# Starting the first two output-projection tiles of the second block beside the end of its grouped-query attention

A Trainium2 kernel in raw Bass, reviewed for correctness before it was run.

## The reference

~~~python
import jax, jax.numpy as jnp
from jax import lax
import numpy as np
import math
D_MODEL = 1024
BATCH = 1
SEQ = 1024
DEPTH = 1
GRID_W = 64
EPS = 1e-6
D_MIX = D_MODEL
NA_HEAD_DIM = 64
NA_WIDTH = D_MIX // 2
NA_HEADS = NA_WIDTH // NA_HEAD_DIM
NA_KH = 8
NA_KW = 16
DN_HEAD_DIM = 128
DN_WIDTH = D_MIX - NA_WIDTH
DN_HEADS = DN_WIDTH // DN_HEAD_DIM
DN_CONV = 5
DN_CHUNK = 64
IN_SIZES = (NA_WIDTH,) * 4 + (DN_WIDTH,) * 4 + (DN_HEADS,) * 4
D_IN = sum(IN_SIZES)
def _rmsnorm(x, w):
    xf = x.astype(jnp.float32)
    y = xf * lax.rsqrt(jnp.mean(xf * xf, axis=-1, keepdims=True) + EPS) * w.astype(jnp.float32)
    return y.astype(x.dtype)
def _l2norm(t):
    return t * lax.rsqrt(jnp.sum(t * t, axis=-1, keepdims=True) + EPS)
def _split_proj(p):
    offsets = [int(o) for o in np.cumsum(IN_SIZES)[:-1]]
    return jnp.split(p, offsets, axis=-1)
def _neighbourhood_attention(q, k, v, rpb):
    B, L, H, Dh = q.shape
    rows = L // GRID_W
    kh = min(NA_KH, rows)
    to_grid = lambda t: t.reshape(B, rows, GRID_W, H, Dh).transpose(0, 3, 1, 2, 4)
    qg, kg, vg = to_grid(q), to_grid(k), to_grid(v)
    cols = np.arange(GRID_W)
    cs = np.clip(cols - NA_KW // 2, 0, GRID_W - NA_KW)
    col_idx = cs[:, None] + np.arange(NA_KW)[None, :]
    col_bias = rpb[:, :, col_idx - cols[:, None] + NA_KW - 1]
    scale = Dh ** -0.5
    def row_fn(r):
        rs = jnp.clip(r - kh // 2, 0, rows - kh)
        q_r = lax.dynamic_index_in_dim(qg, r, axis=2, keepdims=False)
        k_sel = jnp.take(lax.dynamic_slice_in_dim(kg, rs, kh, axis=2), col_idx, axis=3)
        v_sel = jnp.take(lax.dynamic_slice_in_dim(vg, rs, kh, axis=2), col_idx, axis=3)
        dr = rs + jnp.arange(kh) - r + NA_KH - 1
        bias = jnp.take(col_bias, dr, axis=1).transpose(0, 2, 1, 3)
        s = jnp.einsum('bhwd,bhiwjd->bhwij', q_r, k_sel).astype(jnp.float32) * scale + bias.astype(jnp.float32)
        p = jax.nn.softmax(s.reshape(B, H, GRID_W, kh * NA_KW), axis=-1).reshape(s.shape).astype(v.dtype)
        return jnp.einsum('bhwij,bhiwjd->bhwd', p, v_sel)
    o = lax.map(row_fn, jnp.arange(rows))
    return o.transpose(1, 0, 3, 2, 4).reshape(B, L, H * Dh)
def _centred_depthwise_conv(x, w):
    c = x.shape[-1]
    return lax.conv_general_dilated(
        x, w[:, None, :].astype(x.dtype), window_strides=(1,),
        padding=[(DN_CONV // 2, DN_CONV // 2)],
        dimension_numbers=('NWC', 'WIO', 'NWC'), feature_group_count=c)
def _gated_delta_chunked(q, k, v, g, beta):
    B, H, L, Dk = q.shape
    Dv = v.shape[-1]
    C = DN_CHUNK
    N = L // C
    q = q * (Dk ** -0.5)
    ch = lambda t: t.reshape((B, H, N, C) + t.shape[3:])
    q, k, v, g, beta = ch(q), ch(k), ch(v), ch(g), ch(beta)
    g = jnp.cumsum(g, axis=-1)
    tri = np.tril(np.ones((C, C), dtype=bool))
    strict = np.tril(np.ones((C, C), dtype=bool), -1)
    diff = g[..., :, None] - g[..., None, :]
    decay = jnp.where(tri, jnp.exp(jnp.where(tri, diff, 0.0)), 0.0)
    kb = k * beta[..., None]
    a_mat = jnp.where(strict, jnp.einsum('bhncd,bhnsd->bhncs', kb, k) * decay, 0.0) + jnp.eye(C, dtype=jnp.float32)
    rhs = jnp.concatenate([v * beta[..., None], kb * jnp.exp(g)[..., None]], axis=-1)
    sol = lax.linalg.triangular_solve(a_mat, rhs, left_side=True, lower=True, unit_diagonal=True)
    u, w = sol[..., :Dv], sol[..., Dv:]
    intra = jnp.einsum('bhncd,bhnsd->bhncs', q, k) * decay
    def step(S, inp):
        q_c, k_c, u_c, w_c, g_c, a_c = inp
        v_new = u_c - jnp.einsum('bhcd,bhde->bhce', w_c, S)
        o = jnp.einsum('bhcd,bhde->bhce', q_c * jnp.exp(g_c)[..., None], S) + jnp.einsum('bhcs,bhse->bhce', a_c, v_new)
        g_last = g_c[..., -1]
        S = S * jnp.exp(g_last)[..., None, None] + jnp.einsum(
            'bhcd,bhce->bhde', k_c * jnp.exp(g_last[..., None] - g_c)[..., None], v_new)
        return S, o
    xs = tuple(jnp.moveaxis(t, 2, 0) for t in (q, k, u, w, g, intra))
    S0 = jnp.zeros((B, H, Dk, Dv), jnp.float32)
    _, o = lax.scan(step, S0, xs)
    return jnp.moveaxis(o, 0, 2).reshape(B, H, L, Dv)
def _layer(x, norm_w, w_in, qk_gain_q, qk_gain_k, rpb, conv_w, a_log, dt_bias, dn_norm_w, w_out):
    B, L, _ = x.shape
    h = _rmsnorm(x, norm_w)
    proj = jnp.einsum('bld,de->ble', h, w_in)
    aq, ak, av, az, dq, dk, dv, dz, b_f, a_f, b_b, a_b = _split_proj(proj)
    heads = lambda t, n: t.reshape(B, L, n, -1)
    aq = _rmsnorm(heads(aq, NA_HEADS), qk_gain_q)
    ak = _rmsnorm(heads(ak, NA_HEADS), qk_gain_k)
    attn = _neighbourhood_attention(aq, ak, heads(av, NA_HEADS), rpb) * jax.nn.silu(az)
    qkv = jax.nn.silu(_centred_depthwise_conv(jnp.concatenate([dq, dk, dv], axis=-1), conv_w))
    dq, dk, dv = jnp.split(qkv, 3, axis=-1)
    to_bhld = lambda t: heads(t, DN_HEADS).astype(jnp.float32).transpose(0, 2, 1, 3)
    dq, dk, dv = _l2norm(to_bhld(dq)), _l2norm(to_bhld(dk)), to_bhld(dv)
    def gates(b, a, d):
        beta = jax.nn.sigmoid(b.astype(jnp.float32))
        g = -jnp.exp(a_log[d].astype(jnp.float32)) * jax.nn.softplus(a.astype(jnp.float32) + dt_bias[d].astype(jnp.float32))
        return g.transpose(0, 2, 1), beta.transpose(0, 2, 1)
    g_f, beta_f = gates(b_f, a_f, 0)
    g_b, beta_b = gates(b_b, a_b, 1)
    flip = lambda t: jnp.flip(t, axis=2)
    o_f = _gated_delta_chunked(dq, dk, dv, g_f, beta_f)
    o_b = flip(_gated_delta_chunked(flip(dq), flip(dk), flip(dv), flip(g_b), flip(beta_b)))
    o = (o_f + o_b).transpose(0, 2, 1, 3)
    o = o * lax.rsqrt(jnp.mean(o * o, axis=-1, keepdims=True) + EPS) * dn_norm_w.astype(jnp.float32)
    o = o * jax.nn.silu(heads(dz, DN_HEADS).astype(jnp.float32))
    delta = o.reshape(B, L, DN_WIDTH).astype(x.dtype)
    y = jnp.einsum('ble,ed->bld', jnp.concatenate([attn, delta], axis=-1), w_out)
    return x + y
def first_inputs(seed: int = 0) -> dict:
    key = jax.random.key(seed)
    ks = jax.random.split(key, 12)
    f32 = jnp.float32
    x = jax.random.normal(ks[0], (BATCH, SEQ, D_MODEL), f32)
    norm_w = 1.0 + 0.02 * jax.random.normal(ks[1], (DEPTH, D_MODEL), f32)
    w_in = jax.random.normal(ks[2], (DEPTH, D_MODEL, D_IN), f32) * D_MODEL ** -0.5
    qk_gain_q = 1.0 + 0.02 * jax.random.normal(ks[3], (DEPTH, NA_HEAD_DIM), f32)
    qk_gain_k = 1.0 + 0.02 * jax.random.normal(ks[4], (DEPTH, NA_HEAD_DIM), f32)
    rpb = 0.02 * jax.random.normal(ks[5], (DEPTH, NA_HEADS, 2 * NA_KH - 1, 2 * NA_KW - 1), f32)
    conv_w = jax.random.normal(ks[6], (DEPTH, DN_CONV, 3 * DN_WIDTH), f32) * DN_CONV ** -0.5
    a_log = jnp.log(jax.random.uniform(ks[7], (DEPTH, 2, DN_HEADS), f32, 1.0, 16.0))
    u = jax.random.uniform(ks[8], (DEPTH, 2, DN_HEADS), f32)
    dt = jnp.exp(u * (jnp.log(0.1) - jnp.log(0.001)) + jnp.log(0.001))
    dt_bias = dt + jnp.log(-jnp.expm1(-dt))
    dn_norm_w = 1.0 + 0.02 * jax.random.normal(ks[9], (DEPTH, DN_HEAD_DIM), f32)
    w_out = jax.random.normal(ks[10], (DEPTH, D_MIX, D_MODEL), f32) * D_MIX ** -0.5
    return {'x': x, 'norm_w': norm_w, 'w_in': w_in, 'qk_gain_q': qk_gain_q, 'qk_gain_k': qk_gain_k,
            'rpb': rpb, 'conv_w': conv_w, 'a_log': a_log, 'dt_bias': dt_bias,
            'dn_norm_w': dn_norm_w, 'w_out': w_out}
def first_block(x, norm_w, w_in, qk_gain_q, qk_gain_k, rpb, conv_w, a_log, dt_bias, dn_norm_w, w_out):
    for l in range(DEPTH):
        x = _layer(x, norm_w[l], w_in[l], qk_gain_q[l], qk_gain_k[l], rpb[l], conv_w[l],
                   a_log[l], dt_bias[l], dn_norm_w[l], w_out[l])
    return x
MIX_WIDTH = D_MODEL
FNET_WIDTH = MIX_WIDTH // 2
FNET_GROUPS = 4
FNET_GROUP_DIM = FNET_WIDTH // FNET_GROUPS
HEAD_DIM = 64
N_Q_HEADS = (MIX_WIDTH - FNET_WIDTH) // HEAD_DIM
N_KV_HEADS = 2
GQA_GROUP = N_Q_HEADS // N_KV_HEADS
ATTN_WIDTH = N_Q_HEADS * HEAD_DIM
KV_WIDTH = N_KV_HEADS * HEAD_DIM
IN_WIDTH = FNET_WIDTH + ATTN_WIDTH + 2 * KV_WIDTH
D_FF = 2752
AXIS_DIM = HEAD_DIM // 2
ROPE_THETA = 10000.0
Q_BLOCK = 128
def rms_norm(x, g):
    xf = x.astype(jnp.float32)
    y = xf * lax.rsqrt(jnp.mean(xf * xf, axis=-1, keepdims=True) + EPS)
    return (y * g.astype(jnp.float32)).astype(x.dtype)
def swiglu(h, w_gate, w_up, w_down):
    return (jax.nn.silu(h @ w_gate) * (h @ w_up)) @ w_down
def axial_rope_tables(seq):
    rows = seq // GRID_W
    row_idx = jnp.repeat(jnp.arange(rows, dtype=jnp.float32), GRID_W)
    col_idx = jnp.tile(jnp.arange(GRID_W, dtype=jnp.float32), rows)
    inv_freq = ROPE_THETA ** (-jnp.arange(0, AXIS_DIM, 2, dtype=jnp.float32) / AXIS_DIM)
    ang_r = row_idx[:, None] * inv_freq[None, :]
    ang_c = col_idx[:, None] * inv_freq[None, :]
    return jnp.cos(ang_r), jnp.sin(ang_r), jnp.cos(ang_c), jnp.sin(ang_c)
def rotate(x, cos, sin):
    half = x.shape[-1] // 2
    x1, x2 = x[..., :half], x[..., half:]
    c = cos[None, :, None, :].astype(x.dtype)
    s = sin[None, :, None, :].astype(x.dtype)
    return jnp.concatenate([x1 * c - x2 * s, x1 * s + x2 * c], axis=-1)
def apply_axial_rope(x, tables):
    cr, sr, cc, sc = tables
    return jnp.concatenate([rotate(x[..., :AXIS_DIM], cr, sr),
                            rotate(x[..., AXIS_DIM:], cc, sc)], axis=-1)
def fourier_mixer(hf, fnet_w, fnet_b):
    b, s, _ = hf.shape
    g = hf.reshape(b, s, FNET_GROUPS, FNET_GROUP_DIM).astype(jnp.float32)
    mixed = jnp.real(jnp.fft.fft2(g, axes=(1, 3), norm="ortho")).astype(hf.dtype)
    out = jnp.einsum('bsgc,gcd->bsgd', mixed, fnet_w) + fnet_b[None, None]
    return out.reshape(b, s, FNET_WIDTH)
def gqa_attention(q, k, v, q_norm, k_norm):
    b, s, _ = q.shape
    q = rms_norm(q.reshape(b, s, N_Q_HEADS, HEAD_DIM), q_norm)
    k = rms_norm(k.reshape(b, s, N_KV_HEADS, HEAD_DIM), k_norm)
    v = v.reshape(b, s, N_KV_HEADS, HEAD_DIM)
    tables = axial_rope_tables(s)
    q = apply_axial_rope(q, tables)
    k = apply_axial_rope(k, tables)
    scale = 1.0 / math.sqrt(HEAD_DIM)
    n_blocks = s // Q_BLOCK
    qb = q.reshape(b, n_blocks, Q_BLOCK, N_KV_HEADS, GQA_GROUP, HEAD_DIM)
    qb = jnp.moveaxis(qb, 1, 0)
    def attend_block(q_blk):
        scores = jnp.einsum('bqhgd,bkhd->bhgqk', q_blk, k).astype(jnp.float32) * scale
        p = jax.nn.softmax(scores, axis=-1).astype(v.dtype)
        return jnp.einsum('bhgqk,bkhd->bqhgd', p, v)
    o = lax.map(attend_block, qb)
    o = jnp.moveaxis(o, 0, 1)
    return o.reshape(b, s, ATTN_WIDTH)
def second_inputs(seed: int = 0) -> dict:
    key = jax.random.key(seed)
    ks = jax.random.split(key, 20)
    D, F = D_MODEL, D_FF
    nrm = lambda k, shape, fan_in: jax.random.normal(k, shape, jnp.float32) * fan_in ** -0.5
    gain = lambda k, n: 1.0 + 0.05 * jax.random.normal(k, (n,), jnp.float32)
    return {
        "x": jax.random.normal(ks[0], (BATCH, SEQ, D), jnp.float32),
        "ffn1_norm": gain(ks[1], D),
        "ffn1_w_gate": nrm(ks[2], (D, F), D),
        "ffn1_w_up": nrm(ks[3], (D, F), D),
        "ffn1_w_down": nrm(ks[4], (F, D), F),
        "mix_norm": gain(ks[5], D),
        "w_in": nrm(ks[6], (D, IN_WIDTH), D),
        "fnet_w": nrm(ks[7], (FNET_GROUPS, FNET_GROUP_DIM, FNET_GROUP_DIM), FNET_GROUP_DIM),
        "fnet_b": 0.02 * jax.random.normal(ks[8], (FNET_GROUPS, FNET_GROUP_DIM), jnp.float32),
        "q_norm": gain(ks[9], HEAD_DIM),
        "k_norm": gain(ks[10], HEAD_DIM),
        "w_out": nrm(ks[11], (MIX_WIDTH, D), MIX_WIDTH),
        "ffn2_norm": gain(ks[12], D),
        "ffn2_w_gate": nrm(ks[13], (D, F), D),
        "ffn2_w_up": nrm(ks[14], (D, F), D),
        "ffn2_w_down": nrm(ks[15], (F, D), F),
        "final_norm": gain(ks[16], D),
    }
def second_block(x, ffn1_norm, ffn1_w_gate, ffn1_w_up, ffn1_w_down, mix_norm, w_in,
              fnet_w, fnet_b, q_norm, k_norm, w_out, ffn2_norm, ffn2_w_gate,
              ffn2_w_up, ffn2_w_down, final_norm):
    for _ in range(DEPTH):
        x = x + 0.5 * swiglu(rms_norm(x, ffn1_norm), ffn1_w_gate, ffn1_w_up, ffn1_w_down)
        h = rms_norm(x, mix_norm)
        u = h @ w_in
        o0 = FNET_WIDTH
        o1 = o0 + ATTN_WIDTH
        o2 = o1 + KV_WIDTH
        f_out = fourier_mixer(u[..., :o0], fnet_w, fnet_b)
        a_out = gqa_attention(u[..., o0:o1], u[..., o1:o2], u[..., o2:], q_norm, k_norm)
        x = x + jnp.concatenate([f_out, a_out], axis=-1) @ w_out
        x = x + 0.5 * swiglu(rms_norm(x, ffn2_norm), ffn2_w_gate, ffn2_w_up, ffn2_w_down)
    return rms_norm(x, final_norm)
def setup_inputs(seed=0):
    out = dict(first_inputs(seed))
    for name, value in second_inputs(seed + 1).items():
        if name != "x":
            out[name + "_2"] = value
    return out
def reference(
    x, norm_w, w_in, qk_gain_q, qk_gain_k, rpb, conv_w, a_log, dt_bias, dn_norm_w, w_out,
    ffn1_norm_2, ffn1_w_gate_2, ffn1_w_up_2, ffn1_w_down_2, mix_norm_2, w_in_2, fnet_w_2,
    fnet_b_2, q_norm_2, k_norm_2, w_out_2, ffn2_norm_2, ffn2_w_gate_2, ffn2_w_up_2,
    ffn2_w_down_2, final_norm_2,
):
    x = first_block(
        x, norm_w, w_in, qk_gain_q, qk_gain_k, rpb, conv_w, a_log, dt_bias, dn_norm_w, w_out,
    )
    return second_block(
        x, ffn1_norm_2, ffn1_w_gate_2, ffn1_w_up_2, ffn1_w_down_2, mix_norm_2, w_in_2, fnet_w_2,
        fnet_b_2, q_norm_2, k_norm_2, w_out_2, ffn2_norm_2, ffn2_w_gate_2, ffn2_w_up_2,
        ffn2_w_down_2, final_norm_2,
    )
_drawn_inputs = setup_inputs
def setup_inputs(seed=0):
    import zlib
    import numpy as np
    out = dict(_drawn_inputs(seed))
    spreads = {}
    factors = {'norm_w': 4.018,
     'qk_gain_q': 8.0,
     'qk_gain_k': 8.0,
     'rpb': 24.357,
     'dn_norm_w': 6.159,
     'ffn1_norm_2': 2.84,
     'mix_norm_2': 2.731,
     'fnet_b_2': 40.096,
     'q_norm_2': 8.0,
     'k_norm_2': 8.0,
     'ffn2_norm_2': 10.456}
    for name, (base, spread) in spreads.items():
        noise = np.random.default_rng([zlib.crc32(name.encode()), seed]).standard_normal(out[name].shape)
        drawn = base * np.exp(spread * noise) if base else spread * noise
        out[name] = __import__('jax').numpy.asarray(drawn.astype(out[name].dtype))
    for name, factor in factors.items():
        out[name] = (out[name] * factor).astype(out[name].dtype)
    return out
~~~

## The kernel before

This version passed the check below.

Parts that the change does not touch are left out, as marked.

~~~python
import itertools
import numpy as np
from contextlib import ExitStack
L = 1024
D = 1024
KC = D // 128
FF = 2752
FT = 22
GROUPS = [4, 4, 4, 4, 3, 3]
EPS = 1e-6
N_INPROJ = 33
NEG = -1.0e30
IN_ORDER = [32]
for _c, _rows in enumerate([(12, 24, 16, 0, 4, 8, 20, 28), (24, 16, 0, 4, 8, 20, 12, 28), (24, 16, 0, 4, 8, 20, 12, 28),
                            (24, 16, 0, 4, 20, 28, 8, 12)]):
    IN_ORDER += [_r + _c for _r in _rows]
def const_columns():
    cols = {}
    at = 0
    for name, n in [("norm1", 8), ("ffn1", 8), ("mixn", 8), ("ffn2", 8), ("fin", 8), ("gq", 1), ("gk", 1),
                    ("qn", 1), ("kn", 1), ("dnw", 1), ("one", 1), ("conv", 60), ("alog", 1), ("dtb", 1), ("fb", 4),
                    ("eps", 1), ("eps64", 1), ("eps128", 1),
# ... lines 23 to 72 left out
def build(nc, A):
    import concourse.bass as bass
    from concourse import mybir
    F = mybir.dt.float32
    R = mybir.dt.float32r
    ACT = mybir.ActivationFunctionType
    ALU = mybir.AluOpType
    AX = mybir.AxisListType.X
    MUL, ADD, SUB, MAX = ALU.mult, ALU.add, ALU.subtract, ALU.max
# ... lines 82 to 84 left out
    def sig(name, step=1):
        s = Sig(top.enter_context(nc.semaphore(name)), step)
# ... lines 87 to 102 left out
    def sb(stack, shape, dt=F, side=None):
        made[0] += 1
        return stack.enter_context(nc.sbuf_tensor(f"t{made[0]}", shape, dt, side=side))
    scr = lambda n, shape: nc.dram_tensor(n, shape, F, kind="Internal").ap()
# ... lines 107 to 112 left out
    ps = top.enter_context(nc.psum_tensor("ps", [128, 8, 512], F))
# ... lines 114 to 147 left out
    W_DFT = stream([N_INPROJ + 85 + m for m in range(3)])
    W_TAB = [W_DFT + 1, W_DFT + 2]
    W_OUT2 = twice(N_INPROJ + 88, 8)
    FFN2_PLAN = ffn_stream(N_INPROJ + 96)
    NW = len(tile_at)
    cst = sb(top, [128, ncst])
    C = lambda n, i=0, w=1: cst[:, cols[n][0] + i:cols[n][0] + i + w]
    nh = sb(top, [128, 46])
    NH = lambda n, i=0: nh[:, cols[n][0] + i:cols[n][0] + i + 1]
    IDENT = C("ident", 0, 128)
    ONES = C("ones", 0, 128)
    BONES = C("bones", 0, 128)
    TRI = [C("tri", 0, 128), C("tri", 128, 128)]
    X = sb(top, [128, KC, L])
    NR, NS, AHEAD = 4, 3, 2
# ... lines 163 to 173 left out
    I_ = Tiles()
# ... lines 175 to 186 left out
    D_ = Tiles()
# ... lines 188 to 192 left out
    N_ = Tiles()
# ... lines 194 to 226 left out
    B_ = Tiles()
# ... lines 228 to 236 left out
    M_, Q_ = Tiles(), Tiles()
# ... lines 238 to 264 left out
    B2 = Tiles()
    with ExitStack() as st:
        B2.H, B2.Lo = sb(st, [128, KC, L], R), sb(st, [128, KC, L], R)
        with ExitStack() as s2:
            B2.tmp = [sb(s2, [128, L]) for _ in range(4)]
        F2 = Tiles()
        with ExitStack() as s2:
            F2.AB = [(sb(s2, [128, L], R), sb(s2, [128, L], R)) for _ in range(5)]
            F2.sg, F2.ab = B_.gq[:, 0, :], [B_.gq[:, 1 + i, :] for i in range(2)]
            F2.out = B_.gq[:, 3, :]
    bb.close()
    def mm3(e, out, a, b, start, stop):
        (ah, al), (bh, bl) = a, b
        e.matmul(out, ah, bh, start=start, stop=False)
        e.matmul(out, ah, bl, start=False, stop=False)
        return e.matmul(out, al, bh, start=False, stop=stop)
    halves = [slice(0, 512), slice(512, 1024)]
    tok = [slice(128 * t, 128 * t + 128) for t in range(8)]
    table = [None]
    def act(e, out, in_, fn, scale=1.0, bias=None):
        if fn in (ACT.Exp, ACT.Ln) and table[0] != "lnexp":
            table[0] = "lnexp"
            e.preload_act_table_set("natural_log_exp_and_others")
        elif fn == ACT.Silu:
            table[0] = "silu"
        if bias is None:
            return e.activation(out, in_, fn, scale=scale)
        return e.activation(out, in_, fn, scale=scale, bias=bias)
    def ts(e, out, a, s1, s2, op0, op1=None):
        if op1 is None:
            return e.tensor_scalar(out, a, s1, None, op0)
        return e.tensor_scalar(out, a, s1, s2, op0, op1)
    ends = {n: sig("end_" + n) for n in ("pe", "act", "dve", "pool")}
    def phase_end(e, w, me, name, stores=(), who=("pe", "act", "dve", "pool"), also=()):
        if me is not None:
            e.drain().then_inc(*ends[me].up(name))
        for n in who:
            if n != me:
                w.wait_ge(ends[n], name)
        for s, key in also:
            w.wait_ge(s, key)
        for s in stores:
            if me is None:
                s.note(name)
            w.wait_ge(s, name)
    consts = dma("cst")
    scaled = sig("nh")
    w_load = dma("w", NR)
    w_hi, w_lo, w_used = sig("w_hi"), sig("w_lo"), sig("w_used")
    bufs_of = lambda n: I_ if n < N_INPROJ else B_
    first_raw = {N_INPROJ + i: D_.k[i][:] for i in range(2)}
    first_sp = {N_INPROJ + i: D_.first[i] for i in range(2)}
    def raw_of(n):
        return first_raw[n] if n in first_raw else bufs_of(n).raw[n % NR][:]
    def weights_of(n):
        if n in first_sp:
            hi, lo = first_sp[n]
            return hi[:], lo[:]
        hi, lo = bufs_of(n).sp[n % NS]
        return hi[:], lo[:]
    def sp_weights(e, w, n):
        if n >= NR and n - NR >= (0 if n < N_INPROJ else N_INPROJ):
            w.wait_ge(w_lo, n - NR)
        e.dma_start(raw_of(n), A["wts"][tile_at[n]]).then_inc(*w_load[n % NR].up(n))
    def act_weights(e, w, n):
        w.wait_ge(w_load[n % NR], n)
        if n >= NS:
            w.wait_ge(w_used, n - NS)
        act(e, weights_of(n)[0], raw_of(n), ACT.Copy).then_inc(*w_hi.up(n))
    def pool_weights(e, w, n):
        w.wait_ge(w_hi, n)
        hi, lo = weights_of(n)
        e.tensor_tensor(lo, raw_of(n), hi.bitcast(F), SUB).then_inc(*w_lo.up(n))
    def pe_half(e, w, n, out, half, H, Lo, ready, order=tuple(range(KC))):
        hi, lo = weights_of(n)
        w.wait_ge(w_lo, n)
        for i, k in enumerate(order):
            for s, key in ready(k):
# ... lines 343 to 364 left out
    def pe_inproj(e, w):
        def factor(buf, before):
# ... lines 367 to 369 left out
            m.then_inc(*p_sum.up("x"))
        def turn(n, src, size):
            buf, before = aside.take(("turn", n), [(p_tk, n)] if n else [(p_gd, "gt")])
            for s, key in before:
# ... lines 374 to 380 left out
        for n in steps_in:
            if n < N_INPROJ:
# ... lines 383 to 385 left out
                if n == 0:
                    hi, lo = weights_of(n)
                    w.wait_ge(w_lo, n)
                    for k in range(KC):
                        for s, key in ready(k):
                            w.wait_ge(s, key)
                        for h in halves:
                            m = mm3(e, slot(n)[:, h], (hi[:, tok[k]], lo[:, tok[k]]),
                                    (I_.H[:, k, h], I_.Lo[:, k, h]), k == 0, k == KC - 1)
                    m.then_inc(*w_used.up(n))
                else:
                    pe_half(e, w, n, slot(n % 3)[:, halves[0]], 0, I_.H, I_.Lo, ready)
# ... lines 398 to 410 left out
            if 0 < n < N_INPROJ:
                pe_half(e, w, n, slot(n % 3)[:, halves[1]], 1, I_.H, I_.Lo, ready).then_inc(*w_used.up(n))
            if n == 1:
                buf, before = aside.take("x", [(p_var, "x")])
# ... lines 415 to 440 left out
    def dve_inproj(e, w):
        for k in range(KC):
            w.wait_ge(p_hi, k)
            e.scalar_tensor_tensor(I_.Lo[:, k, :], X[:, k, :], NH("norm1", k), I_.H[:, k, :].bitcast(F), MUL,
                                   SUB).then_inc(*p_lo.up(k))
        for k in range(1, KC):
            w.wait_ge(p_sq, k)
# ... lines 448 to 488 left out
        def gates_3():
# ... lines 490 to 497 left out
            e.tensor_copy(egl[:], total)
            e.tensor_tensor(ed[:], total, G[:], SUB).then_inc(*p_gd.up("ed"))
        for n in steps_in:
            m = n - 3
# ... lines 502 to 509 left out
            if 0 <= m < N_INPROJ:
                if m == 0:
                    variance("x")
                    factor(I_.rs[:], "x", EPS * D)
                w.wait_ge(w_used, m)
                if m >= 4:
                    old = m - 4
# ... lines 517 to 547 left out
    def act_inproj(e, w):
        act_weights(e, w, 0)
        for k in range(KC):
            w.wait_ge(x_in[k], k)
            act(e, I_.H[:, k, :], X[:, k, :], ACT.Copy, scale=NH("norm1", k)).then_inc(*p_hi.up(k))
        act_weights(e, w, 1)
        act_weights(e, w, 2)
# ... lines 555 to 588 left out
        for n in steps_in:
# ... lines 590 to 607 left out
            if normed(m):
# ... lines 609 to 611 left out
                else:
                    w.wait_ge(p_sum, last)
                act(e, I_.t1[:], y_of(m), ACT.Square).then_inc(*p_square.up(m))
                last = m
# ... lines 616 to 622 left out
            for m, turned in ((n - 2, kind_of(n - 2) in ("v", "dv")), (n - 3, kind_of(n - 3) == "dk")):
                if turned:
                    w.wait_ge(p_turn, m)
                    if last_tk is not None:
                        w.wait_ge(store_tk, last_tk)
                    act(e, I_.tk[:], slot(3), ACT.Copy).then_inc(*p_tk.up(m))
                    last_tk = m
    def pool_inproj(e, w):
# ... lines 631 to 900 left out
    NA = Attention(N_, na_pairs, True, "na_")
# ... lines 902 to 935 left out
    NA_GATES = [14, 22, 35, 38]
# ... lines 937 to 1009 left out
    HD = [(h, d) for h in range(4) for d in range(2)]
# ... lines 1011 to 1024 left out
    LEV = [D_.dm[:, l, :] for l in range(2)]
    NEGM = [D_.dm[:, 2 + d, :] for d in range(2)]
# ... lines 1027 to 1036 left out
    EARLY = {10: ("kk", 0, 0), 11: ("kk", 0, 1), 12: ("tr", 0, 0), 13: ("tr", 0, 1), 14: ("kk", 1, 0), 15: ("kk", 1, 1),
# ... lines 1038 to 1052 left out
    LEVELS = [("P", 0, 0), ("P", 1, 0), ("XY", 0, 0), ("P", 2, 0), ("XY", 1, 0), ("P", 3, 0), ("XY", 2, 0),
# ... lines 1054 to 1179 left out
    def sp_gather(e, w, b):
        for x in range(2):
# ... lines 1182 to 1184 left out
            T = D_.RR[0][:, 2 * h:2 * h + 2, :] if b == 0 else D_.RR[h - 1][:]
# ... lines 1186 to 1330 left out
    def dve_delta(e, w):
# ... lines 1332 to 1340 left out
        def level(b, unit, r):
# ... lines 1342 to 1357 left out
            if what == "XY" or d == 1:
                w.wait_ge(l_x, key)
                e.tensor_tensor(X_[:], X_[:], r[("x",) + key], SUB).then_inc(*l_x1.up(key))
            if what == "XY" or d == 0:
                w.wait_ge(l_y, key)
                e.tensor_tensor(Y_[:], Y_[:], r[("y",) + key], SUB).then_inc(*l_y1.up(key))
            if what == "F" and d == 1:
                w.wait_ge(l_x1, key)
                e.tensor_tensor(v8(X_), v8(X_), bcl(beta[:, :, hd_of(h, d)]), MUL).then_inc(*d_tb_v.up((h, d)))
        def scan(b, r, between):
            for n in range(8):
                cs = [(a,) + chain(b, a) for a in range(4)]
# ... lines 1370 to 1438 left out
    def act_delta(e, w):
        def backward(h):
            w.wait_ge(d_tr, h)
            act(e, D_.R[h][1][:], slots_d["tr", h], ACT.Copy).then_inc(*d_r1.up(h))
        def first_x(b, a, r):
            h, d = chain(b, a)
            w.wait_ge(d_xt, (h, d))
            act(e, D_.X[h][d][:], r["xt", h, d], ACT.Copy).then_inc(*d_x0.up((h, d)))
        def level(b, unit):
            what, a, l = unit
# ... lines 1449 to 1456 left out
            if what == "F" and d == 0:
# ... lines 1458 to 1460 left out
                m.then_inc(*d_tb.up((h, d)))
        def scan(b, r, between):
            for n in range(8):
                between(2 * n)
                for a in range(4):
                    h, d = chain(b, a)
                    key = (h, d, n)
                    w.wait_ge(s_p2, key)
                    act(e, vn_of(a), r[("2",) + key][:, 0:128], ACT.Copy).then_inc(*s_vn.up(key))
                between(2 * n + 1)
                for a in range(4):
# ... lines 1472 to 1560 left out
    NORMS = [(stage, s) for stage in ("ffn1", "mixn", "ffn2", "fin") for s in range(2)]
    norm_before = {b: a for a, b in zip(NORMS, NORMS[1:])}
    squares, temp = B_.sq[:, halves[0]], B_.sq[:, halves[1]]
    def pe_slot(w, key, until, of):
        p, before = of.take(key, until)
        for s, k in before:
            w.wait_ge(s, k)
        return p
    def pe_factor(e, w, stage, s):
        p = pe_slot(w, ("sum", stage, s), [(b_f0, (stage, s))], banks)
        w.wait_ge(b_acc, (stage, s, KC - 1))
        e.matmul(p, ONES, B_.acc[:, halves[s]], start=True, stop=True).then_inc(*b_sum.up((stage, s)))
    def pe_tile(e, w, n, T, s, ready, until, order=tuple(range(KC))):
        p = pe_slot(w, n, until, banks)
        pe_half(e, w, n, p, s, T.H, T.Lo, ready, order).then_inc(*w_used.up(n))
    def act_factor(e, w, stage, s, last):
        p, rs = banks["sum", stage, s], B_.rs[:, halves[s]]
        w.wait_ge(b_sum, (stage, s))
# ... lines 1579 to 1582 left out
        if last is not None:
            w.wait_ge(b_ev, last)
        act(e, rs, temp, ACT.Exp, scale=-0.5).then_inc(*b_rs.up((stage, s)))
        w.wait_ge(b_rs, (stage, s))
# ... lines 1587 to 1594 left out
    def act_squares(e, w, stage, s, k, ready):
        w.wait_ge(*ready)
        prev = norm_before.get((stage, s))
        if k == 0:
            if NORMS.index((stage, s)) >= 2:
                w.wait_ge(b_sum, NORMS[NORMS.index((stage, s)) - 2])
            act(e, B_.acc[:, halves[s]], X[:, k, halves[s]], ACT.Square).then_inc(*b_sq.up((stage, s, k)))
        else:
            if k > 1:
                w.wait_ge(b_acc, (stage, s, k - 1))
            elif prev:
                w.wait_ge(b_acc, prev + (KC - 1,))
            act(e, squares, X[:, k, halves[s]], ACT.Square).then_inc(*b_sq.up((stage, s, k)))
    def pool_squares(e, w, stage, s, k):
        if k:
            w.wait_ge(b_sq, (stage, s, k))
            if k > 1:
                w.wait_ge(b_acc, (stage, s, k - 1))
            acc = B_.acc[:, halves[s]]
            e.tensor_tensor(acc, acc, squares, ADD).then_inc(*b_acc.up((stage, s, k)))
    def act_operand(e, w, stage, s, k, T, ready):
        w.wait_ge(*ready)
        h = halves[s]
        act(e, T.H[:, k, h], X[:, k, h], ACT.Copy, scale=NH(stage, k)).then_inc(*b_hi.up((stage, s, k)))
    def dve_operand(e, w, stage, s, k, T):
        w.wait_ge(b_hi, (stage, s, k))
        h = halves[s]
        e.scalar_tensor_tensor(T.Lo[:, k, h], X[:, k, h], NH(stage, k), T.H[:, k, h].bitcast(F), MUL,
                               SUB).then_inc(*b_lo.up((stage, s, k)))
    ready_of = lambda stage, s: lambda k: [(b_lo, (stage, s, k))]
    reload_in = [x_in, na_load[0] + na_load[1]]
    mix_in = dma("mix", 4)
    class OutProj:
        def __init__(self, name, first, T, order, src, stage):
            self.name, self.first, self.T, self.order, self.src, self.stage = name, first, T, order, src, stage
        def n(self, s, m):
            return self.first + KC * s + m
    OUT1 = OutProj("out1", W_OUT1, B_, (2, 4, 5, 6, 7, 3, 0, 1), lambda k: X[:, k, :], "ffn1")
    OUT2 = OutProj("out2", W_OUT2, B2, (4, 5, 6, 7, 0, 1, 2, 3),
                   lambda k: B2.tmp[k][:] if k < 4 else B_.gq[:, k - 4, :], "ffn2")
    def pe_outproj(e, w, P):
        for s in range(2):
            for m in range(KC):
                pe_tile(e, w, P.n(s, m), P.T, s, ready_of(P.name, s), [(b_x, (P.name, s, m))], P.order)
                if (s, m) == (1, 1):
                    pe_factor(e, w, P.stage, 0)
    def act_outproj(e, w, P):
        def large(s, k):
            if P is OUT2 and k < 4:
                w.wait_ge(mix_in[k], "in")
            if P is OUT1 and k < 4:
                w.wait_ge(na_back[k], "back")
            act(e, P.T.H[:, k, halves[s]], P.src(k)[:, halves[s]], ACT.Copy).then_inc(*b_hi.up((P.name, s, k)))
        for i, k in enumerate(P.order):
            large(0, k)
        for s in range(2):
            for m in range(KC):
                act_weights(e, w, P.n(s, m) + 2)
                if s == 0:
                    large(1, P.order[m])
                    if m:
                        act_squares(e, w, P.stage, 0, m - 1, (b_x, (P.name, 0, m - 1)))
                else:
                    if m == 0:
                        act_squares(e, w, P.stage, 0, KC - 1, (b_x, (P.name, 0, KC - 1)))
                    else:
                        act_squares(e, w, P.stage, 1, m - 1, (b_x, (P.name, 1, m - 1)))
                    act_operand(e, w, P.stage, 0, m, P.T, (w_used, P.n(0, KC - 1)))
                    if m == 2:
                        act_factor(e, w, P.stage, 0, None if P is OUT1 else W_DFT - 1)
        act_squares(e, w, P.stage, 1, KC - 1, (b_x, (P.name, 1, KC - 1)))
    def dve_outproj(e, w, P):
        def small(s, k):
            h = halves[s]
            w.wait_ge(b_hi, (P.name, s, k))
            e.tensor_tensor(P.T.Lo[:, k, h], P.src(k)[:, h], P.T.H[:, k, h].bitcast(F),
                            SUB).then_inc(*b_lo.up((P.name, s, k)))
        for k in P.order:
            small(0, k)
        for s in range(2):
            for m in range(KC):
                if s == 0:
                    small(1, P.order[m])
                w.wait_ge(w_used, P.n(s, m))
                if P is OUT1:
                    w.wait_ge(reload_in[s][m], ("again", s))
                x = X[:, m, halves[s]]
                e.tensor_tensor(x, x, banks[P.n(s, m)], ADD).then_inc(*b_x.up((P.name, s, m)))
                if s == 1:
                    dve_operand(e, w, P.stage, 0, m, P.T)
                    if m == 3:
                        dve_factor(e, w, P.stage, 0)
    def pool_outproj(e, w, P):
        for s in range(2):
            for m in range(KC):
                pool_weights(e, w, P.n(s, m) + 2)
                if m:
                    pool_squares(e, w, P.stage, s, m - 1)
                elif s:
                    pool_squares(e, w, P.stage, 0, KC - 1)
        pool_squares(e, w, P.stage, 1, KC - 1)
    class Ffn:
        def __init__(self, name, plan, T, F, stage, after, out):
            self.name, self.T, self.F, self.stage, self.after, self.out, self.plan = name, T, F, stage, after, out, plan
            self.n_of = {(s, i): n for what, s, i, n in plan if what == "gate_up"}
            self.end_of = {(s, g): n + 3 for what, s, g, n in plan if what == "down"}
            self.group_of = [g for g, k in enumerate(GROUPS) for _ in range(k)]
            self.first_of = [sum(GROUPS[:g]) for g in range(len(GROUPS))]
# ... lines 1703 to 1726 left out
    def pe_ffn(e, w, P):
        for what, s, i, n in P.plan:
# ... lines 1729 to 1736 left out
            else:
                first, nk = P.first_of[i], GROUPS[i]
                for o, ks in down_order(s, i, nk):
                    nw = n + o // 2
                    hi, lo = weights_of(nw)
                    if ks[0] == 0:
                        pe_slot(w, (P.name, s, i, o), [P.x_ready(s, i, o)], banks)
                        w.wait_ge(w_lo, nw)
                    p = banks[P.name, s, i, o]
                    for k in ks:
# ... lines 1747 to 1755 left out
                    if ks[-1] == nk - 1:
                        m.then_inc(*(w_used.up(nw) if o % 2 else b_dn.up((P.name, s, i, o))))
    def dve_ffn(e, w, P):
        if P is FFN2:
            w.wait_ge(b_hi, (OUT2.name, 1, OUT2.order[-1]))
            w.wait_ge(b_lo, (OUT2.name, 1, OUT2.order[-1]))
        for what, s, i, n in P.plan:
            h = halves[s]
            if what == "gate_up":
# ... lines 1765 to 1767 left out
                sg, ab, rs = P.gate(j), P.up(j), B_.rs[:, h]
                w.wait_ge(w_used, n)
                if j >= 2:
                    w.wait_ge(f_mul, (P.name, j - 2))
# ... lines 1772 to 1774 left out
                if i < FT - 1:
                    r, up = slice(0, 128), n + 1
                    w.wait_ge(w_used, n + 1)
                    e.tensor_tensor(ab, banks[n + 1], rs, MUL).then_inc(*b_ev.up(up))
                else:
# ... lines 1780 to 1787 left out
                if i == FT - 1:
                    w.wait_ge(f_hi, (P.name, j))
                    ah = P.pair(j)[0]
                    e.tensor_tensor(ah[64:128, :], ab[r, :], ah[r, :].bitcast(F), SUB).then_inc(*f_lo_half.up((P.name, j)))
                if s == 1 and 4 <= i < 8 and P.after == "mixn":
                    dve_operand(e, w, "mixn", 0, 2 * i - 8, P.T)
# ... lines 1794 to 1796 left out
            else:
                for o in range(KC):
                    w.wait_ge(*P.down_done(s, i, o, n + o // 2))
                    w.wait_ge(*(P.x_ready(s, i - 1, o) if i else (b_lo, (P.stage, s, o))))
                    e.scalar_tensor_tensor(X[:, o, h], banks[P.name, s, i, o], 0.5, X[:, o, h], MUL,
                                           ADD).then_inc(*P.x_ready(s, i, o)[0].up((P.name, s, i, o)))
# ... lines 1803 to 1806 left out
    def act_ffn(e, w, P):
        if P is FFN2:
            w.wait_ge(b_lo, (OUT2.name, 1, OUT2.order[-1]))
        for what, s, i, n in P.plan:
            if what == "gate_up":
# ... lines 1812 to 1824 left out
                if j >= 10:
                    w.wait_ge(w_used, P.end_of[(j - 10) // FT, P.group_of[(j - 10) % FT]])
                act(e, P.pair(j)[0][r, :], P.up(j)[r, :], ACT.Copy).then_inc(*f_hi.up((P.name, j)))
                if s == 1 and i < 4:
                    for k in (2 * i, 2 * i + 1):
# ... lines 1830 to 1843 left out
    def pool_ffn(e, w, P):
        if P is FFN2:
            w.wait_ge(b_lo, (OUT2.name, 1, OUT2.order[-1]))
        for what, s, i, n in P.plan:
            if what == "gate_up":
                j = FT * s + i
                pool_next(e, w, n)
                if i < FT - 1:
                    pool_next(e, w, n + 1)
                    w.wait_ge(f_hi, (P.name, j))
                    ah, al = P.pair(j)
                    e.tensor_tensor(al, P.up(j), ah.bitcast(F), SUB).then_inc(*f_lo.up((P.name, j)))
                if s == 1 and i < 4:
                    pool_squares(e, w, P.after, 0, 2 * i)
# ... lines 1858 to 1884 left out
    TH = lambda g: B_.H[:, g, :]
    TL = lambda g: B_.H[:, 4 + g, :]
    AWH, AWL, AW = B_.Lo[:, 0, :], B_.Lo[:, 1, :], M_.eo[:, 0:512]
# ... lines 1888 to 1892 left out
    def pe_mix2(e, w):
# ... lines 1894 to 1921 left out
        hi, lo = weights_of(W_DFT)
        w.wait_ge(w_lo, W_DFT)
        for x in range(2):
            p = pe_slot(w, ("aw", x), [(z_awl, x)], banks)
            m = mm3(e, p, (hi[:, tok[x]], lo[:, tok[x]]), (hi[:, 256:768], lo[:, 256:768]), True, True)
            m.then_inc(*(z_aw.up(0) if x == 0 else w_used.up(W_DFT)))
        for g in range(4):
            for x in range(2):
                n = W_TAB[x]
                hi, lo = weights_of(n)
                w.wait_ge(w_lo, n)
                p = pe_slot(w, ("a", g, x), [(z_csl, (g, x))], banks)
                w.wait_ge(z_lo, (g, x))
                for a in range(2):
                    for t in range(2):
                        r, c = tok[4 * x + 2 * a + t], slice(512 * a + 256 * t, 512 * a + 256 * t + 256)
                        m = mm3(e, p[:, 256 * a:256 * a + 256], (TH(g)[:, r], TL(g)[:, r]), (hi[:, c], lo[:, c]),
                                t == 0, t == 1)
                m.then_inc(*(z_a.up((g, x)) if g < 3 else w_used.up(n)))
        for g in range(4):
            for x in range(2):
# ... lines 1943 to 1950 left out
    def act_mix2(e, w):
        K, Q0 = Normed("k"), Normed(0)
        for s in range(2):
            for m in range(10):
# ... lines 1955 to 1962 left out
                if (s, m) == (1, 2):
                    for x in range(2):
                        w.wait_ge(v_turn, x)
                        act(e, Q_.V[:, halves[x]], banks["v", x], ACT.Copy).then_inc(*v_copy.up(x))
                if (s, m) == (1, 5):
                    act_norm(e, w, Q0, 0)
# ... lines 1969 to 1972 left out
        act_next(e, w, W_DFT)
        w.wait_ge(w_used, in2(1, 9))
        for g in range(4):
            if g == 3:
                act_norm(e, w, Q0, 10)
            for x in range(2):
                w.wait_ge(z_turn, (g, x))
                act(e, TH(g)[:, halves[x]], banks["z", g, x], ACT.Copy).then_inc(*z_hi.up((g, x)))
        for x in range(2):
            w.wait_ge(*aw_done(x))
            act(e, AWH[:, halves[x]], banks["aw", x], ACT.Copy).then_inc(*z_awh.up(x))
            if x == 0:
                act(e, AW, banks["aw", x], ACT.Copy).then_inc(*z_awh.up("full"))
        act_next(e, w, W_TAB[0])
        for g in range(4):
            for x in range(2):
                w.wait_ge(*a_done(g, 1))
                to, read = cs_places(TH(g), x)
                act(e, to, read(banks["a", g, x]), ACT.Copy).then_inc(*z_csh.up((g, x)))
        act_next(e, w, W_TAB[1])
        for g in range(4):
            for x in range(2):
# ... lines 1995 to 1998 left out
                else:
                    act(e, Q_.res[:, g, halves[x]], banks["b", g, x], ACT.Copy).then_inc(*z_res.up((g, x)))
    def dve_folds(e, w, g):
        z, E, O = M_.Z[:, g, :], M_.eo[:, 0:512], M_.eo[:, 512:1024]
# ... lines 2003 to 2005 left out
        e.tensor_tensor(E, z[:, 0:512], z[:, 512:1024], ADD)
        e.tensor_tensor(O, z[:, 0:512], z[:, 512:1024], SUB).then_inc(*z_eo.up(g))
        w.wait_ge(z_eo, g)
        e.tensor_tensor(z[:, 0:256], E[:, 0:256], E[:, 256:512], ADD)
# ... lines 2010 to 2013 left out
    def dve_mix2(e, w):
        K, Q0 = Normed("k"), Normed(0)
        for s in range(2):
            h = halves[s]
            for m in range(10):
                n = in2(s, m)
                w.wait_ge(w_used, n)
                if s and m >= 7:
                    w.wait_ge(q2_store[m - 7], (0, m))
                e.tensor_tensor(in2_to(s, m), banks[n], B_.rs[:, h], MUL).then_inc(*b_ev.up(n))
                if (s, m) == (0, 4):
                    dve_factor(e, w, "mixn", 1)
# ... lines 2026 to 2040 left out
        for g in range(4):
# ... lines 2042 to 2045 left out
            for x in range(2):
                h = halves[x]
                w.wait_ge(z_hi, (g, x))
                e.tensor_tensor(TL(g)[:, h], banks["z", g, x], TH(g)[:, h].bitcast(F), SUB).then_inc(*z_lo.up((g, x)))
        for x in range(2):
            h = halves[x]
            w.wait_ge(z_awh, x if x else "full")
            e.tensor_tensor(AWL[:, h], banks["aw", x], AWH[:, h].bitcast(F), SUB).then_inc(*z_awl.up(x))
        for g in range(4):
            for x in range(2):
# ... lines 2056 to 2059 left out
                hi, read = cs_places(TH(g).bitcast(F), x)
                e.tensor_tensor(cs_places(TL(g), x)[0], read(p), hi, SUB).then_inc(*z_csl.up((g, x)))
    def pool_mix2(e, w):
        K, Q0 = Normed("k"), Normed(0)
# ... lines 2064 to 2096 left out
    GQ = Attention(Q_, gqa_pairs, False, "gq_", 1)
# ... lines 2098 to 2135 left out
    def act_norm(e, w, N, step):
# ... lines 2137 to 2153 left out
        elif step == 10:
            w.wait_ge(q_add, c)
            if c != "k" and c >= 2:
                w.wait_ge(GQ.score, (last_pair(c - 2), 1))
            act(e, N.hi[:], N.n[:], ACT.Copy).then_inc(*q_hi.up(c))
    def dve_norm(e, w, N, step):
        c = N.c
        if step == 1:
# ... lines 2162 to 2187 left out
    def pool_norm(e, w, N, step):
# ... lines 2189 to 2193 left out
        elif step == 10:
            w.wait_ge(q_hi, c)
            e.tensor_tensor(N.lo[:], N.n[:], N.hi[:].bitcast(F), SUB).then_inc(*q_lo.up(c))
    def norms_between(e, w, norm):
        later = {c: Normed(c) for c in range(1, 4)}
        def between(i):
            for c in range(1, 4):
                k = i - (8 * c - 7)
                if k == -1:
                    norm(e, w, later[c], 0)
                if 0 <= k <= 5:
                    for s in (2 * k, 2 * k + 1):
                        if s:
                            norm(e, w, later[c], s)
        return between
    def pe_gqa(e, w):
        GQ.sring.until[:] = [banks.until[2] + banks.until[3], banks.until[4] + banks.until[5]]
        GQ.tring.until[:] = [banks.until[6], banks.until[7], banks.until[0]]
        before_o = banks.until[1]
        def place_512(i):
            if i == 0:
                for s, k in before_o:
                    w.wait_ge(s, k)
                w.wait_ge(z_csl, (3, 1))
                for g in range(4):
                    m = e.matmul(GQ.o[:, g:g + 1], AW[:, tok[g]], M_.ny[:, g:g + 1], start=True, stop=True)
                m.then_inc(*z_ny.up(0))
        pe_attention(e, w, GQ, gqa_operands, norms_between(e, w, pe_norm), place_512)
    def act_gqa(e, w):
        w.wait_ge(w_lo, W_OUT2 + 1)
        def beside(i):
            if i == 0:
                w.wait_ge(z_ny, 0)
                act(e, M_.ny_out[:], GQ.o[:, 0:4], ACT.Copy).then_inc(*z_nyr.up(0))
            if i == 3:
                w.wait_ge(q2_store[2], (1, 9))
        act_attention(e, w, GQ, norms_between(e, w, act_norm), beside)
    def dve_gqa(e, w):
        dve_attention(e, w, GQ, lambda c: B_.gq[:, c, :], None, norms_between(e, w, dve_norm))
    def pool_gqa(e, w):
        for g in range(4):
            pool_spread(e, w, g)
        between = norms_between(e, w, pool_norm)
        for i in range(len(gqa_pairs) + 4):
            pool_attention(e, w, GQ, i)
            between(i)
    def sp_gqa(e, w):
        for c in range(1, 4):
            w.wait_ge(q_n, c - 1)
            w.wait_ge(q2_store[c - 1], (1, 6 + c))
            e.dma_start(Q_.raw[:], pj[2 + c]).then_inc(*raw_load.up(c))
            if c == 1:
                for g in range(4):
                    w.wait_ge(z_y, g)
                    e.dma_start(mixd2[g], Q_.yb[:, g, :]).then_inc(*yb_store[g % 2].up(g))
    fo_store = dma("fo", 4)
    f_out = sig("f_out")
    def result(s, k):
        return F2.out[:, halves[k % 2]] if s == 0 else B_.raw[k % 4][:, halves[k // 4]]
    def dve_result(e, w, s, k):
        if s == 0 and k >= 2:
            w.wait_ge(fo_store[k % 2], (s, k - 2))
        if s == 1 and k == 0:
            w.wait_ge(w_lo, NW - 1)
        w.wait_ge(*FFN2.x_ready(s, final_group, k))
        e.scalar_tensor_tensor(result(s, k), X[:, k, halves[s]], NH("fin", k), B_.rs[:, halves[s]], MUL,
                               MUL).then_inc(*f_out.up((s, k)))
    def sp_result(e, w, s, k):
        w.wait_ge(f_out, (s, k))
        e.dma_start(A["out"][k][:, halves[s]], result(s, k)).then_inc(*fo_store[k % 2 if s == 0 else 2 + k % 2].up((s, k)))
    def pe_final(e, w):
        pe_factor(e, w, "fin", 1)
    def act_final(e, w):
        act_factor(e, w, "fin", 1, (FFN2.last_up(1), "up"))
    def dve_final(e, w):
        dve_factor(e, w, "fin", 1)
        for k in range(KC):
            dve_result(e, w, 1, k)
    def sp_final(e, w):
        for k in range(KC):
            sp_result(e, w, 1, k)
        for s in range(2):
            for k in (KC - 2, KC - 1):
                w.wait_ge(fo_store[k % 2 + 2 * s], (s, k))
    pj_stores = store_ev + [store_tk] + row_store
    ffn_end = lambda P: dict(who=("act", "dve", "pool"), also=[(w_used, P.end)])
    def pe_all(e, w):
        w.wait_ge(consts, 0)
        pe_inproj(e, w)
        pe_na(e, w)
        pe_delta(e, w)
        phase_end(e, w, "pe", "delta")
        pe_outproj(e, w, OUT1)
        pe_ffn(e, w, FFN1)
        pe_mix2(e, w)
        pe_gqa(e, w)
        phase_end(e, w, "pe", "gqa")
        pe_outproj(e, w, OUT2)
        pe_ffn(e, w, FFN2)
        pe_final(e, w)
    def act_all(e, w):
        table[0] = "lnexp"
        e.preload_act_table_set("natural_log_exp_and_others")
        w.wait_ge(scaled, 0)
        act_inproj(e, w)
        act_na(e, w)
        act_delta(e, w)
        phase_end(e, w, "act", "delta")
        act_outproj(e, w, OUT1)
        act_ffn(e, w, FFN1)
        phase_end(e, w, "act", "ffn1", **ffn_end(FFN1))
        act_mix2(e, w)
        act_gqa(e, w)
        phase_end(e, w, "act", "gqa")
        act_outproj(e, w, OUT2)
        act_ffn(e, w, FFN2)
        act_final(e, w)
    def dve_all(e, w):
        w.wait_ge(consts, 0)
        ts(e, nh[:], cst[:, 0:46], -0.5, None, MUL).then_inc(*scaled.up(0))
        w.wait_ge(scaled, 0)
        dve_inproj(e, w)
        dve_na(e, w)
        dve_delta(e, w)
        phase_end(e, w, "dve", "delta")
        dve_outproj(e, w, OUT1)
        dve_ffn(e, w, FFN1)
        phase_end(e, w, "dve", "ffn1", **ffn_end(FFN1))
        dve_mix2(e, w)
        dve_gqa(e, w)
# ... lines 2324 to 2340 left out
    def sp_all(e, w):
# ... lines 2342 to 2346 left out
        def again(s, k):
            w.wait_ge(b_lo, (OUT1.name, s, k))
            e.dma_start(X[:, k, halves[s]], A["xT"][k][:, halves[s]]).then_inc(*reload_in[s][k].up(("again", s)))
        for n in range(N_INPROJ + len(first_raw), N_INPROJ + NR):
# ... lines 2351 to 2401 left out
def _tiles(w, pad_to=None):
    K, M = w.shape
    return np.ascontiguousarray(w.reshape(K // 128, 128, M // 128, 128).transpose(2, 1, 0, 3)).reshape(M // 128, 128, K)
def _layout(inputs):
    f = np.float32
    I = {k: np.asarray(v) for k, v in inputs.items()}
# ... lines 2408 to 2531 left out
def kernel(**inputs):
# ... lines 2533 to 2537 left out
    for name, a in _layout(inputs).items():
        a = np.ascontiguousarray(a)
        arrays[f"in_{name}_dram"] = a
        A[name] = nc.dram_tensor(f"in_{name}_dram", a.shape, _mybir.dt.from_np(a.dtype), kind="ExternalInput").ap()
    A["out"] = nc.dram_tensor("out_0_dram", (8, 128, L), _mybir.dt.float32, kind="ExternalOutput").ap()
# ... lines 2543 to 2546 left out
~~~

## The change

The PE would otherwise idle at the end of the attention phase until every engine has drained. This version splits the first halves of the first two finished attention chunks into high and low parts while attention is still running, and keeps them in the free query buffer `Q_.Q[0]`. The PE starts the first two tiles of OUT2 with these two K chunks between its own end-of-phase signal and its wait for the others. `pe_outproj` then resumes the two open accumulations with the remaining six chunks.

~~~diff
--- before.py
+++ after.py
@@ -294,11 +294,13 @@
         if op1 is None:
             return e.tensor_scalar(out, a, s1, None, op0)
         return e.tensor_scalar(out, a, s1, s2, op0, op1)
     ends = {n: sig("end_" + n) for n in ("pe", "act", "dve", "pool")}
-    def phase_end(e, w, me, name, stores=(), who=("pe", "act", "dve", "pool"), also=()):
+    def phase_end(e, w, me, name, stores=(), who=("pe", "act", "dve", "pool"), also=(), beside=None):
         if me is not None:
             e.drain().then_inc(*ends[me].up(name))
+        if beside is not None:
+            beside(e, w)
         for n in who:
             if n != me:
                 w.wait_ge(ends[n], name)
         for s, key in also:
@@ -1631,11 +1633,42 @@
             return self.first + KC * s + m
     OUT1 = OutProj("out1", W_OUT1, B_, (2, 4, 5, 6, 7, 3, 0, 1), lambda k: X[:, k, :], "ffn1")
     OUT2 = OutProj("out2", W_OUT2, B2, (4, 5, 6, 7, 0, 1, 2, 3),
                    lambda k: B2.tmp[k][:] if k < 4 else B_.gq[:, k - 4, :], "ffn2")
+    FIRST_K = OUT2.order[:2]
+    first_of = lambda i: tuple(q[:, halves[i]] for q in Q_.Q[0])
+    def pe_out2_begin(e, w):
+        for m in range(2):
+            n = OUT2.n(0, m)
+            hi, lo = weights_of(n)
+            p = pe_slot(w, n, [(b_x, (OUT2.name, 0, m))], banks)
+            w.wait_ge(w_lo, n)
+            for i, k in enumerate(FIRST_K):
+                w.wait_ge(b_lo, (OUT2.name, 0, k))
+                mm3(e, p, (hi[:, tok[k]], lo[:, tok[k]]), first_of(i), i == 0, False)
+    def act_out2_begin(e, w):
+        w.wait_ge(GQ.score, (last_pair(2), 1))
+        for i, k in enumerate(FIRST_K):
+            w.wait_ge(GQ.out, 2 * (k - 4))
+            act(e, first_of(i)[0], OUT2.src(k)[:, halves[0]], ACT.Copy).then_inc(*b_hi.up((OUT2.name, 0, k)))
+    def dve_out2_begin(e, w):
+        for i, k in enumerate(FIRST_K):
+            hi, lo = first_of(i)
+            w.wait_ge(b_hi, (OUT2.name, 0, k))
+            e.tensor_tensor(lo, OUT2.src(k)[:, halves[0]], hi.bitcast(F), SUB).then_inc(*b_lo.up((OUT2.name, 0, k)))
     def pe_outproj(e, w, P):
         for s in range(2):
             for m in range(KC):
+                if P is OUT2 and (s, m) in ((0, 0), (0, 1)):
+                    n = P.n(s, m)
+                    hi, lo = weights_of(n)
+                    for k in P.order[2:]:
+                        w.wait_ge(b_lo, (P.name, s, k))
+                        last = k == P.order[-1]
+                        m_ = mm3(e, banks[n], (hi[:, tok[k]], lo[:, tok[k]]), (P.T.H[:, k, halves[s]], P.T.Lo[:, k, halves[s]]),
+                                 False, last)
+                    m_.then_inc(*w_used.up(n))
+                    continue
                 pe_tile(e, w, P.n(s, m), P.T, s, ready_of(P.name, s), [(b_x, (P.name, s, m))], P.order)
                 if (s, m) == (1, 1):
                     pe_factor(e, w, P.stage, 0)
     def act_outproj(e, w, P):
@@ -1643,8 +1676,10 @@
             if P is OUT2 and k < 4:
                 w.wait_ge(mix_in[k], "in")
             if P is OUT1 and k < 4:
                 w.wait_ge(na_back[k], "back")
+            if P is OUT2 and s == 0 and k in FIRST_K:
+                return
             act(e, P.T.H[:, k, halves[s]], P.src(k)[:, halves[s]], ACT.Copy).then_inc(*b_hi.up((P.name, s, k)))
         for i, k in enumerate(P.order):
             large(0, k)
         for s in range(2):
@@ -1665,8 +1700,10 @@
         act_squares(e, w, P.stage, 1, KC - 1, (b_x, (P.name, 1, KC - 1)))
     def dve_outproj(e, w, P):
         def small(s, k):
             h = halves[s]
+            if P is OUT2 and s == 0 and k in FIRST_K:
+                return
             w.wait_ge(b_hi, (P.name, s, k))
             e.tensor_tensor(P.T.Lo[:, k, h], P.src(k)[:, h], P.T.H[:, k, h].bitcast(F),
                             SUB).then_inc(*b_lo.up((P.name, s, k)))
         for k in P.order:
@@ -2226,11 +2263,18 @@
                 w.wait_ge(z_ny, 0)
                 act(e, M_.ny_out[:], GQ.o[:, 0:4], ACT.Copy).then_inc(*z_nyr.up(0))
             if i == 3:
                 w.wait_ge(q2_store[2], (1, 9))
+            if i == 33:
+                act_out2_begin(e, w)
         act_attention(e, w, GQ, norms_between(e, w, act_norm), beside)
     def dve_gqa(e, w):
-        dve_attention(e, w, GQ, lambda c: B_.gq[:, c, :], None, norms_between(e, w, dve_norm))
+        between = norms_between(e, w, dve_norm)
+        def aside(i):
+            between(i)
+            if i == 33:
+                dve_out2_begin(e, w)
+        dve_attention(e, w, GQ, lambda c: B_.gq[:, c, :], None, aside)
     def pool_gqa(e, w):
         for g in range(4):
             pool_spread(e, w, g)
         between = norms_between(e, w, pool_norm)
@@ -2286,9 +2330,9 @@
         pe_outproj(e, w, OUT1)
         pe_ffn(e, w, FFN1)
         pe_mix2(e, w)
         pe_gqa(e, w)
-        phase_end(e, w, "pe", "gqa")
+        phase_end(e, w, "pe", "gqa", beside=pe_out2_begin)
         pe_outproj(e, w, OUT2)
         pe_ffn(e, w, FFN2)
         pe_final(e, w)
     def act_all(e, w):
~~~

## The check

The check is the build for the chip, then a run in the instruction-level simulator with its race detector on. The run must end, and the outputs must be finite and agree with the reference within bounds. The ways it can end:

A. it passes
B. a data race: two accesses to the same memory (SBUF, PSUM or DRAM) that nothing orders, a PSUM bank conflict among them
C. a semaphore race: a wait that different increments can meet, or an increment or clear that is not ordered with a wait and can change what the wait sees
D. deadlock or hang: instructions wait on each other for ever, whether the build finds the cycle, the simulator stops, or the run times out
E. NaN or inf turns up in an output or on the way
F. wrong values: finite, but they differ from the reference by more than the check allows
G. a read of memory that was never written or still holds another tile's data, or an access out of bounds
H. the build refuses the kernel: no space, an operand or instruction that the hardware rules do not allow, or a check of the builder such as low-precision accumulation
I. the chip stops the program with an error

## The review, before the run

**Operands of OUT2, first half (least trusted).** `FIRST_K` is (4, 5). In `act_outproj` and `dve_outproj`, the new `if P is OUT2 and s == 0 and k in FIRST_K: return` skips writing `B2.H[:, k, 0:512]` and `B2.Lo[:, k, 0:512]` for those two chunks. Their values exist only in `first_of(0)` and `first_of(1)`, inside `Q_.Q[0]`.

The PE special case covers only `(s, m) in ((0, 0), (0, 1))`. Tiles (0, 2) to (0, 7) still go through `pe_tile(e, w, P.n(s, m), P.T, s, ..., P.order)`. That call passes `T.H`, `T.Lo` and the whole order, starting with 4 and 5.

Each of these six tiles therefore issues 2 × 3 = 6 matmuls whose moving operand is `B2.H` or `B2.Lo` at k = 4, 5, columns 0:512. That makes 36 matmuls on bytes no instruction has written as B2. The first write there is `act_operand` for "ffn2", which waits for `w_used` of tile (0, 7).

The waits do not help. `ready_of` waits for `b_lo` at ("out2", 0, 4) and ("out2", 0, 5), and `dve_out2_begin` has already raised both for the other buffer.

`Q_.Q[0]` cannot stand in by aliasing. Its two pieces are adjacent halves of one 1024-wide row, while the missing B2 pieces lie 1024 columns apart.

B2 reuses space of earlier phases, so these bytes hold older tiles' data. A simulator that refuses reads of an earlier tile's bytes stops at tile (0, 2). Otherwise 768 of the 1024 output features of the first 512 tokens get two wrong K chunks out of eight, far outside any bound.

**`Q_.Q[0]` after the phase end (second doubt).** The PE raises `ends["pe"]` before `beside`, so the other engines may leave the phase while the PE still reads `Q_.Q[0]`. If that buffer shares bytes with `B2.H`, `B2.Lo` or `B2.tmp`, the ACT, DVE or DMA writes have no order against those reads. The layout is not shown, so this is possible but unproved.

**Filling `Q_.Q[0]`: safe.** Chunk 2 was its last user. ACT waits for `GQ.score` at `(last_pair(2), 1)`, which follows the split of chunk 2 and its scores. DVE waits for ACT through `b_hi`, which also orders its write of the low part after Pool's old one. Key `2 * (k - 4)` fits one `GQ.out` per half chunk.

**PSUM: probably safe.** Takes from `banks` keep their order. The rotation in `pe_gqa` suggests that the next two banks are 2 and 3, the first score slot. Their last readers precede the PE's final probability-times-V products. The old `until` lists alone would not prove this.

**Accumulation: safe.** Only `i == 0` of each tile has start, the two tiles use different banks, and the resumed matmuls use start False with stop on the last k. The Trainium skill's "PSUM — Partial Sum Buffer" says a first matmul clears the written-bits of its own bank only, so the open groups do not disturb each other.

**Weights and counts: safe.** `act_gqa` already waits for `w_lo` at `W_OUT2 + 1`, so both weight tiles are ready. `w_used` rises once per tile in the old order. `b_hi` stays with ACT and `b_lo` with DVE, one increment per key.

**Progress: safe as far as shown.** Pool runs 36 trips and the chunk spacing implies 32 pairs, so i = 33 should be reached on ACT and DVE. ACT's waits there concern work finished long before, and DVE waits only for ACT.

**Numerics and shapes: safe for the early products.** The high/low split is the same, and each moving operand is 128 × 512.

Chances: A 3, B 17, C 1, D 3, E 4, F 26, G 43, H 2, I 1.

Forecast: G.

## The result

The version read memory that it had not written, or went out of bounds.

~~~text
RuntimeError: Attempt to read data for sbuf tensor t184 (id: 189) accessed memory that's potentially conflicting with
  - t166 (line 105, 
~~~

## The repair

A later version passed the same check. Against the failing version:

~~~diff
--- before.py
+++ after.py
@@ -1652,27 +1652,30 @@
             act(e, first_of(i)[0], OUT2.src(k)[:, halves[0]], ACT.Copy).then_inc(*b_hi.up((OUT2.name, 0, k)))
     def dve_out2_begin(e, w):
         for i, k in enumerate(FIRST_K):
             hi, lo = first_of(i)
             w.wait_ge(b_hi, (OUT2.name, 0, k))
             e.tensor_tensor(lo, OUT2.src(k)[:, halves[0]], hi.bitcast(F), SUB).then_inc(*b_lo.up((OUT2.name, 0, k)))
     def pe_outproj(e, w, P):
         for s in range(2):
             for m in range(KC):
-                if P is OUT2 and (s, m) in ((0, 0), (0, 1)):
+                if P is OUT2 and s == 0:
                     n = P.n(s, m)
                     hi, lo = weights_of(n)
-                    for k in P.order[2:]:
-                        w.wait_ge(b_lo, (P.name, s, k))
-                        last = k == P.order[-1]
-                        m_ = mm3(e, banks[n], (hi[:, tok[k]], lo[:, tok[k]]), (P.T.H[:, k, halves[s]], P.T.Lo[:, k, halves[s]]),
-                                 False, last)
-                    m_.then_inc(*w_used.up(n))
+                    if m >= 2:
+                        pe_slot(w, n, [(b_x, (P.name, s, m))], banks)
+                        w.wait_ge(w_lo, n)
+                    for i, k in enumerate(P.order):
+                        if i >= 2 or m >= 2:
+                            w.wait_ge(b_lo, (P.name, s, k))
+                            x = first_of(i) if i < 2 else (P.T.H[:, k, halves[s]], P.T.Lo[:, k, halves[s]])
+                            last = mm3(e, banks[n], (hi[:, tok[k]], lo[:, tok[k]]), x, i == 0, i == KC - 1)
+                    last.then_inc(*w_used.up(n))
                     continue
                 pe_tile(e, w, P.n(s, m), P.T, s, ready_of(P.name, s), [(b_x, (P.name, s, m))], P.order)
                 if (s, m) == (1, 1):
                     pe_factor(e, w, P.stage, 0)
     def act_outproj(e, w, P):
         def large(s, k):
             if P is OUT2 and k < 4:
                 w.wait_ge(mix_in[k], "in")
             if P is OUT1 and k < 4:
~~~

## Why

**The fault.** The change gives two K chunks of OUT2's first half a new home and moves only part of their readers. `FIRST_K = OUT2.order[:2]` is (4, 5). `act_out2_begin` and `dve_out2_begin` write the high and low parts of these chunks into `first_of(i)`, which lies in `Q_.Q[0]`.

Both OUT2 writers then skip the old home. The line `if P is OUT2 and s == 0 and k in FIRST_K: return` stands in `large` and in `small`. So nothing writes `B2.H[:, k, 0:512]` or `B2.Lo[:, k, 0:512]` for k = 4, 5 before OUT2's first half reads them. The next writers are `act_operand` and `dve_operand` for "ffn2", and the first of these waits for `(w_used, P.n(0, KC - 1))`, the last tile of that half.

The reader was changed only under `if P is OUT2 and (s, m) in ((0, 0), (0, 1)):`. Those tiles take chunks 4 and 5 from `first_of` and the other six from `P.T`. Tiles (0, 2) to (0, 7) fall through to `pe_tile(..., P.order)`, and `pe_half(e, w, n, p, s, T.H, T.Lo, ready, order)` walks all eight chunks of `B2`, beginning with 4. That is 6 tiles × 2 chunks × 3 matmuls = 36 matmuls with an operand that was never filled.

**Why no wait stops it.** `ready_of` waits for `b_lo` at ("out2", 0, 4) and ("out2", 0, 5). `dve_out2_begin` has raised both keys, but for `Q_.Q[0]`. The semaphore names a chunk, not a buffer, so the wait passes and the read meets an earlier tile's bytes. The message fits this: a read of t184 touches memory that potentially conflicts with t166, a tensor made earlier.

**The repair.** The condition becomes `if P is OUT2 and s == 0:`, so all eight tiles of the half take the special path. The line that removes the fault is `x = first_of(i) if i < 2 else (P.T.H[:, k, halves[s]], P.T.Lo[:, k, halves[s]])`. Chunks 4 and 5 now come from the buffer that holds them.

Because tiles m ≥ 2 no longer go through `pe_tile`, the repair adds their `pe_slot` and `w.wait_ge(w_lo, n)`. The start flag `i == 0` opens their accumulation. For m < 2 the test `if i >= 2 or m >= 2` skips the two chunks already summed, so these tiles still resume with start False. Renaming `m_` to `last` and writing the stop flag as `i == KC - 1` change nothing.

This cures the cause: the operand read is the one written, and the repaired version passed. The two early returns, the `*_out2_begin` functions and the `beside` hook stay as they were, and the check reported nothing against them once every reader followed.

**The other doubt.** The PE still raises its end signal before `beside`, and the repaired version reads `Q_.Q[0]` longer, through tile (0, 7). It passed with the race detector on. So no conflict was reported over that buffer there.

**Not settled.** The message is cut off. Line 105 is the `return` in `sb`, the helper that makes these SBUF tensors, so it does not tell t166 from any other tensor made there. That t184 is `B2.H` is inferred from `mm3`, whose first matmul reads the high part; it is not printed. The instruction is not named either.

## On a chip

It would do harm on a chip: the six tiles would multiply the weights of two chunks by whatever an earlier phase left in those bytes. That gives wrong sums for 768 of the 1024 features this projection yields for the first 512 tokens, which the following FFN then reads, and no wait in the code would stop it. This rests on the code alone; it was not run on a chip.

## The review in hindsight

The review named the cause and the letter. The step that decided it was to set the scope of the skipped writes against the scope of the changed reader: "The PE special case covers only `(s, m) in ((0, 0), (0, 1))`", while the writers skip chunks 4 and 5 for the whole first half. It then asked why the waits pass and found that `b_lo` had been raised for the other buffer.

It also ruled out that `Q_.Q[0]` might stand in by aliasing, by comparing distances within a row.

Its second doubt, the PE's reads of `Q_.Q[0]` after its end signal, was marked unproved. The repaired version keeps those reads, lengthens them and passes.

## What to carry to other kernels

When a change moves part of an operand to another buffer and skips the old write, list every reader of the old place, trip by trip, and compare their range with the range of the skip. Here the skip covered a half of eight tiles and the new read covered two. A semaphore key that means "chunk k is ready" does not say in which buffer, so a satisfied wait is no proof that the bytes being read were written.
